# Interleaved feed-forward pair order, a smaller early set, chained residual loads, and a new raw-buffer layout and split final scaling in the down projection

A Trainium2 kernel in Tile, reviewed for correctness before it was run.

## The reference

~~~python
import jax, jax.numpy as jnp
from jax import lax
import numpy as np
D_MODEL = 1024
BATCH = 1
SEQ = 1024
DEPTH = 1
HEAD_DIM = 64
N_SWA_HEADS = 8
N_SWA_KV = 2
WINDOW = 128
BLOCK = 128
N_DSA_HEADS = 4
N_IDX_HEADS = 4
IDX_DIM = 64
TOPK_MAX = 256
N_MEM_HEADS = 4
MEM_LEN = 256
N_BRANCH = 3
D_FF = 4 * D_MODEL
ROPE_THETA = 10000.0
EPS = 1e-6
SWA_WIDTH = N_SWA_HEADS * HEAD_DIM
SWA_KV_WIDTH = N_SWA_KV * HEAD_DIM
DSA_WIDTH = N_DSA_HEADS * HEAD_DIM
MEM_WIDTH = N_MEM_HEADS * HEAD_DIM
IN_SPLITS = (SWA_WIDTH, SWA_KV_WIDTH, SWA_KV_WIDTH,
             DSA_WIDTH, HEAD_DIM, HEAD_DIM,
             N_IDX_HEADS * IDX_DIM, IDX_DIM, N_IDX_HEADS,
             MEM_WIDTH, N_BRANCH * D_MODEL)
D_IN = sum(IN_SPLITS)
kernel_name = "hybrid_swa_dsa_memory_gated_block"
def rmsnorm(x, g):
    xf = x.astype(jnp.float32)
    y = xf * lax.rsqrt(jnp.mean(xf * xf, axis=-1, keepdims=True) + EPS)
    return (y * g.astype(jnp.float32)).astype(x.dtype)
def rope(x, pos):
    half = x.shape[-1] // 2
    inv_freq = jnp.power(ROPE_THETA, -jnp.arange(half, dtype=jnp.float32) / half)
    ang = pos.astype(jnp.float32)[..., None] * inv_freq
    cos = jnp.cos(ang)[:, :, None, :].astype(x.dtype)
    sin = jnp.sin(ang)[:, :, None, :].astype(x.dtype)
    x1, x2 = x[..., :half], x[..., half:]
    return jnp.concatenate([x1 * cos - x2 * sin, x2 * cos + x1 * sin], axis=-1)
def sliding_window_attention(q, k, v, sinks):
    B, S, Hq, D = q.shape
    Hkv = k.shape[2]
    G = Hq // Hkv
    nb = S // BLOCK
    qb = q.reshape(B, nb, BLOCK, Hkv, G, D)
    def with_prev(t):
        tb = t.reshape(B, nb, BLOCK, Hkv, D)
        prev = jnp.concatenate([jnp.zeros_like(tb[:, :1]), tb[:, :-1]], axis=1)
        return jnp.concatenate([prev, tb], axis=2)
    kw, vw = with_prev(k), with_prev(v)
    scores = jnp.einsum("bnqkgd,bnskd->bnkgqs", qb, kw).astype(jnp.float32) * (D ** -0.5)
    qi = jnp.arange(BLOCK)[:, None]
    sj = jnp.arange(2 * BLOCK)[None, :]
    dist = qi + BLOCK - sj
    blk = jnp.arange(nb)[:, None, None]
    valid = (dist >= 0) & (dist < WINDOW) & ((blk > 0) | (sj >= BLOCK))
    scores = jnp.where(valid[None, :, None, None], scores, -jnp.inf)
    sink = jnp.broadcast_to(
        sinks.reshape(Hkv, G)[None, None, :, :, None, None].astype(jnp.float32),
        scores.shape[:-1] + (1,))
    probs = jax.nn.softmax(jnp.concatenate([scores, sink], axis=-1), axis=-1)[..., :-1]
    out = jnp.einsum("bnkgqs,bnskd->bnqkgd", probs.astype(vw.dtype), vw)
    return out.reshape(B, S, Hq * D)
def dsa_attention(q, k, v, q_idx, k_idx, w_idx):
    B, S = q.shape[:2]
    nb = S // BLOCK
    top_k = min(TOPK_MAX, S // 4)
    key_pos = jnp.arange(S)
    gather = jax.vmap(lambda t, i: t[i])
    def to_blocks(t):
        return jnp.moveaxis(t.reshape((B, nb, BLOCK) + t.shape[2:]), 1, 0)
    def block_fn(args):
        qb, qib, wb, blk = args
        qpos = blk * BLOCK + jnp.arange(BLOCK)
        rel = jax.nn.relu(jnp.einsum("bqhd,bsd->bqhs", qib, k_idx).astype(jnp.float32))
        iscore = jnp.einsum("bqhs,bqh->bqs", rel, wb.astype(jnp.float32))
        iscore = jnp.where(key_pos[None, None, :] <= qpos[None, :, None], iscore, -jnp.inf)
        _, sel = lax.top_k(iscore, top_k)
        kg = gather(k, sel)
        vg = gather(v, sel)
        s = jnp.einsum("bqhd,bqkd->bhqk", qb, kg).astype(jnp.float32) * (HEAD_DIM ** -0.5)
        s = jnp.where((sel <= qpos[None, :, None])[:, None], s, -jnp.inf)
        p = jax.nn.softmax(s, axis=-1)
        return jnp.einsum("bhqk,bqkd->bqhd", p.astype(vg.dtype), vg)
    out = lax.map(block_fn, (to_blocks(q), to_blocks(q_idx), to_blocks(w_idx), jnp.arange(nb)))
    return jnp.moveaxis(out, 0, 1).reshape(B, S, -1)
def memory_cross_attention(q, mem_k, mem_v):
    B, S = q.shape[:2]
    s = jnp.einsum("bqhd,bmhd->bhqm", q, mem_k).astype(jnp.float32) * (HEAD_DIM ** -0.5)
    p = jax.nn.softmax(s, axis=-1)
    return jnp.einsum("bhqm,bmhd->bqhd", p.astype(mem_v.dtype), mem_v).reshape(B, S, -1)
def setup_inputs(seed: int = 0) -> dict:
    key = jax.random.key(seed)
    ks = jax.random.split(key, 20)
    f32 = jnp.float32
    def nrm(k, shape, scale):
        return jax.random.normal(k, shape, f32) * scale
    def gain(k, shape):
        return 1.0 + 0.02 * jax.random.normal(k, shape, f32)
    return {
        "x": nrm(ks[0], (BATCH, SEQ, D_MODEL), 1.0),
        "mem": nrm(ks[1], (BATCH, MEM_LEN, D_MODEL), 1.0),
        "positions": jnp.broadcast_to(jnp.arange(SEQ, dtype=jnp.int32)[None], (BATCH, SEQ)),
        "g_mix": gain(ks[2], (DEPTH, D_MODEL)),
        "w_in": nrm(ks[3], (DEPTH, D_MODEL, D_IN), D_MODEL ** -0.5),
        "b_gate": nrm(ks[4], (DEPTH, N_BRANCH * D_MODEL), 0.01),
        "sinks": nrm(ks[5], (DEPTH, N_SWA_HEADS), 0.5),
        "g_mem": gain(ks[6], (DEPTH, D_MODEL)),
        "w_mem_kv": nrm(ks[7], (DEPTH, D_MODEL, 2 * MEM_WIDTH), D_MODEL ** -0.5),
        "w_proj_swa": nrm(ks[8], (DEPTH, SWA_WIDTH, D_MODEL), SWA_WIDTH ** -0.5),
        "w_proj_dsa": nrm(ks[9], (DEPTH, DSA_WIDTH, D_MODEL), DSA_WIDTH ** -0.5),
        "w_proj_mem": nrm(ks[10], (DEPTH, MEM_WIDTH, D_MODEL), MEM_WIDTH ** -0.5),
        "w_out": nrm(ks[11], (DEPTH, D_MODEL, D_MODEL), D_MODEL ** -0.5),
        "g_mlp": gain(ks[12], (DEPTH, D_MODEL)),
        "w_mlp_in": nrm(ks[13], (DEPTH, D_MODEL, D_FF), D_MODEL ** -0.5),
        "w_mlp_out": nrm(ks[14], (DEPTH, D_FF, D_MODEL), D_FF ** -0.5),
        "g_final": gain(ks[15], (D_MODEL,)),
    }
def reference(x, mem, positions, g_mix, w_in, b_gate, sinks, g_mem, w_mem_kv,
              w_proj_swa, w_proj_dsa, w_proj_mem, w_out, g_mlp, w_mlp_in, w_mlp_out,
              g_final):
    B, S, _ = x.shape
    M = mem.shape[1]
    split_points = np.cumsum(IN_SPLITS)[:-1].tolist()
    idx_scale = (N_IDX_HEADS ** -0.5) * (IDX_DIM ** -0.5)
    for l in range(DEPTH):
        h = rmsnorm(x, g_mix[l])
        proj = jnp.einsum("bsd,de->bse", h, w_in[l])
        (q_s, k_s, v_s, q_d, k_d, v_d, q_i, k_i, w_i, q_m, gate_logits) = jnp.split(
            proj, split_points, axis=-1)
        q_s = rope(q_s.reshape(B, S, N_SWA_HEADS, HEAD_DIM), positions)
        k_s = rope(k_s.reshape(B, S, N_SWA_KV, HEAD_DIM), positions)
        v_s = v_s.reshape(B, S, N_SWA_KV, HEAD_DIM)
        o_swa = sliding_window_attention(q_s, k_s, v_s, sinks[l])
        q_d = rope(q_d.reshape(B, S, N_DSA_HEADS, HEAD_DIM), positions)
        k_d = rope(k_d[:, :, None, :], positions)[:, :, 0]
        q_i = rope(q_i.reshape(B, S, N_IDX_HEADS, IDX_DIM), positions)
        k_i = rope(k_i[:, :, None, :], positions)[:, :, 0]
        o_dsa = dsa_attention(q_d, k_d, v_d, q_i, k_i, w_i * idx_scale)
        m = rmsnorm(mem, g_mem[l])
        mkv = jnp.einsum("bmd,de->bme", m, w_mem_kv[l]).reshape(B, M, 2, N_MEM_HEADS, HEAD_DIM)
        o_mem = memory_cross_attention(q_m.reshape(B, S, N_MEM_HEADS, HEAD_DIM),
                                       mkv[:, :, 0], mkv[:, :, 1])
        gates = jax.nn.sigmoid(gate_logits + b_gate[l]).reshape(B, S, N_BRANCH, D_MODEL)
        merged = (gates[:, :, 0] * jnp.einsum("bse,ed->bsd", o_swa, w_proj_swa[l])
                  + gates[:, :, 1] * jnp.einsum("bse,ed->bsd", o_dsa, w_proj_dsa[l])
                  + gates[:, :, 2] * jnp.einsum("bse,ed->bsd", o_mem, w_proj_mem[l]))
        x = x + jnp.einsum("bsd,de->bse", merged, w_out[l])
        h = rmsnorm(x, g_mlp[l])
        hid = jnp.square(jax.nn.relu(jnp.einsum("bsd,df->bsf", h, w_mlp_in[l])))
        x = x + jnp.einsum("bsf,fd->bsd", hid, w_mlp_out[l])
    return rmsnorm(x, g_final)
_drawn_inputs = setup_inputs
def setup_inputs(seed=0):
    import zlib
    import numpy as np
    out = dict(_drawn_inputs(seed))
    spreads = {}
    factors = {'g_mix': 6.439,
     'b_gate': 33.252,
     'sinks': 64.0,
     'g_mem': 8.0,
     'g_mlp': 9.455,
     'g_final': 8.06}
    for name, (base, spread) in spreads.items():
        noise = np.random.default_rng([zlib.crc32(name.encode()), seed]).standard_normal(out[name].shape)
        drawn = base * np.exp(spread * noise) if base else spread * noise
        out[name] = __import__('jax').numpy.asarray(drawn.astype(out[name].dtype))
    for name, factor in factors.items():
        out[name] = (out[name] * factor).astype(out[name].dtype)
    return out
~~~

## The kernel before

This version passed the check below.

Parts that the change does not touch are left out, as marked.

~~~python
import math
from functools import partial
from contextlib import ExitStack, contextmanager, nullcontext
import numpy as np
import concourse.bass as bass
import concourse.tile as tile
from concourse import mybir
from concourse._compat import with_exitstack
from concourse.masks import make_identity
F32 = mybir.dt.float32
F32R = mybir.dt.float32r
BF16 = mybir.dt.bfloat16
I32 = mybir.dt.int32
AF = mybir.ActivationFunctionType
ALU = mybir.AluOpType
AX = mybir.AxisListType
PSUM = bass.MemoryType.PSUM
DRAM = bass.MemoryType.DRAM
P = 128
D = 1024
S = 1024
NT = S // P
KT = D // P
HD = 64
MEM = 256
TOPK = 256
EPS = 1e-6
DFF = 4096
C_IDX, C_MEMQ, C_DSA, C_GATE = 1152, 1476, 768, 1732
NEG_BIG = -float(2.0 ** 117)
POS_BIG = float(2.0 ** 117)
DSA_AHEAD = 2
EARLY = 10
MERGE_WITH = (range(4), range(4, 6), range(6, 8), ())
GATE_ORDER = [*range(8), *range(16, 24), *range(8, 16)]
GATES_EARLY = 10
TK_GROUPS = (((2, 3, 4, 5), False), ((6, 7), True))
F32_MAX = float(np.finfo(np.float32).max)
RND = float(1.5 * 2 ** 23)
# ... lines 40 to 52 left out
):
# ... lines 54 to 60 left out
    @contextmanager
    def band(name):
        keep = tc.cur_priority
        tc.cur_priority = bands[name]
# ... lines 65 to 68 left out
    dram = ctx.enter_context(tc.tile_pool(name="dram", bufs=1, space=DRAM))
    o_d = [dram.tile([2, P, S], F32, name=f"o_d{i}") for i in range(4)]
    g_d = [dram.tile([P, S], F32, name=f"g_d{i}") for i in range(3 * KT)]
    NPAIR = DFF // (2 * P)
    hid_d = [[dram.tile([P, 4, 512], F32, name=f"hid_d{i}_{q}") for q in range(NPAIR // 4)] for i in range(7)]
    p1_d = [dram.tile([P, 512], F32, name=f"p1_d{i}") for i in range(EARLY)]
    base = ctx.enter_context(tc.tile_pool(name="base", bufs=1))
    base.tile([P, 24], F32, name="pad")
    ident_r = base.tile([P, P], F32R, name="ident")
    ident = ident_r.bitcast(F32)
    def act_copy(o, i):
        nc.scalar.activation(o, i, AF.Copy)
    def big_tiles(pool, nm):
        hi = pool.tile([P, KT, S], F32R, tag="big_hi", name=f"{nm}_hi")
        lo = pool.tile([P, KT, S], F32R, tag="big_lo", name=f"{nm}_lo")
        return hi, lo
    def split_load(slots, shape, srcs, nm, lo_engine):
        pitch = list(shape[:-1]) + [-(-shape[-1] // 64) * 64]
        raw, hi, lo = (pool.tile(pitch, dt, tag=tag, name=f"{part}_{nm}", bufs=bufs)[..., :shape[-1]]
                       for (pool, tag, bufs), dt, part in zip(slots, (F32, F32R, F32R), ("raw", "hi", "lo")))
        for (sl, src) in srcs:
            nc.sync.dma_start(raw if sl is None else raw[sl], src)
        act_copy(hi, raw)
        lo_engine.tensor_tensor(lo, raw, hi.bitcast(F32), op=ALU.subtract)
        return hi, lo
    late = {"pool": None, "n": 0}
    def load_unit(src, nm, lo_engine, shape=(P, KT, P), prio="w"):
        srcs = src if isinstance(src, list) else [(None, src)]
        slots = [(base, "st_raw", 1), (base, "st_hi", 2), (base, "st_lo", 2)]
        if late["pool"]:
            if late["n"] % 2 == 1:
                slots[0] = (late["pool"], "w3_raw", 1)
            if late["n"] % 3 == 2:
                slots[1:] = [(late["pool"], "w3_hi", 1), (late["pool"], "w3_lo", 1)]
            late["n"] += 1
        with band(prio):
            return split_load(slots, shape, srcs, nm, lo_engine)
    def rsqrt_newton(pool, ss, n, nm, acc=None):
        hv = pool.tile([P, n], F32, tag="nr_hv", name=f"hv_{nm}")
        v = pool.tile([P, n], F32, tag="nr_v", name=f"v_{nm}")
        y = pool.tile([P, n], F32, tag="nr_y", name=f"y_{nm}")
        t = pool.tile([P, n], F32, tag="nr_t", name=f"t_{nm}")
        if acc is None:
            nc.vector.tensor_scalar(v, ss, 1.0 / D, EPS, op0=ALU.mult, op1=ALU.add)
        else:
            nc.vector.scalar_tensor_tensor(v, ss, 1.0 / D, acc, op0=ALU.mult, op1=ALU.add)
        nc.vector.tensor_scalar(hv, v, -0.5, None, op0=ALU.mult)
        yi = y.bitcast(I32)
# ... lines 117 to 125 left out
        return y
    def mm3(ps, st_hi, st_lo, mv_hi, mv_lo, first, last):
        nc.tensor.matmul(ps, st_hi, mv_hi, start=first, stop=False)
        nc.tensor.matmul(ps, st_hi, mv_lo, start=False, stop=False)
        nc.tensor.matmul(ps, st_lo, mv_hi, start=False, stop=last)
    ctxB = ExitStack()
    bigA = ctxB.enter_context(tc.tile_pool(name="bigA", bufs=1, side="right", reuse_waits="tile"))
    hT_hi, hT_lo = big_tiles(bigA, "hT")
    ctxA = ExitStack()
    A = ctxA.enter_context(tc.tile_pool(name="A", bufs=1, side="right", reuse_waits="tile"))
    ctxA2 = ExitStack()
    A2 = ctxA2.enter_context(tc.tile_pool(name="A2", bufs=1, reuse_waits="tile"))
    ctxP = ExitStack()
    psA = ctxP.enter_context(tc.tile_pool(name="psA", bufs=1, space=PSUM))
    def tr_bank(nm):
        return psA.tile([P, 512], F32, tag="trsc", name=f"tr_{nm}", bufs=4)
    def sc_bank(nm):
        return psA.tile([P, 512], F32, tag="trsc", name=f"sc_{nm}", bufs=4)
    def pv_bank(nm):
        return psA.tile([P, 512], F32, tag="pv", name=f"pv_{nm}", bufs=1)
    def mm_bank(nm):
        return psA.tile([P, 512], F32, tag="mm", name=f"mm_{nm}", bufs=1)
    def gt_bank(nm):
        return psA.tile([P, 512], F32, tag="gt", name=f"gt_{nm}", bufs=2)
    def p_tile(shape, nm, dt=F32):
        return A.tile(shape, dt, tag="P", name=f"P_{nm}", bufs=4)
    def norm_transpose(src, g, groups, dst_hi, dst_lo, nm, x_tile, t0=0):
        for group in groups:
            xs, ss = [], A2.tile([P, group], F32, tag="n_ss", name=f"ss_{nm}{t0}", bufs=2)
            for j in range(group):
# ... lines 156 to 158 left out
                junk = A2.tile([P, D], BF16, tag="rl", name=f"j_{nm}{t}", bufs=2)
# ... lines 160 to 196 left out
    A2.tile([P, 16], F32, name="pad2")
    ident_f = A2.tile([P, P], F32, tag="rl", name="ident_f", bufs=2)
    make_identity(nc, ident_f)
    act_copy(ident_r, ident_f)
    def load_g():
        g_t = A2.tile([P, D], F32, tag="cum", name="g_mix_t")
# ... lines 203 to 211 left out
    sink8 = A2.tile([P, 8], F32, name="sink8")
    nc.sync.dma_start(sink8, sinks[0].partition_broadcast(P))
    nc.vector.tensor_scalar(sink8, sink8, 8.0, None, op0=ALU.mult)
    invf = A.tile([P, 32], F32, tag="o_sb", name="invf", bufs=2)
# ... lines 216 to 225 left out
    pos = A2.tile([P, NT], F32, name="pos")
    nc.vector.tensor_copy(pos, tpc[:, 0:NT])
    bgate = A.tile([P, 32], F32, name="bgate")
    nc.vector.tensor_copy(bgate[:, :24], tpc[:, 32:56])
    cur_ok = A2.tile([P, P], I32, name="cur_ok")
# ... lines 231 to 233 left out
    c_mask = A.tile([P, 2 * P], BF16, name="c_mask")
# ... lines 235 to 237 left out
    ropeC = A2.tile([P, NT, 32], F32, name="ropeC")
    ropeS = A2.tile([P, NT, 2, 32], F32, name="ropeS")
# ... lines 240 to 255 left out
    def project(chunk, lhs, t, ncols, nm):
# ... lines 257 to 261 left out
        xs = A2.tile([P, ncols], F32, tag="xs", name=f"xs_{nm}", bufs=2)
        act_copy(xs, ps)
        return xs
    def rope(xs, nh, t, nm):
        v = xs[:, :nh * HD].rearrange("p (h two c) -> p h two c", two=2, c=32)
        a = A2.tile([P, nh, 2, 32], F32, tag="ropea", name=f"ra_{nm}", bufs=3)
        b = A2.tile([P, nh, 2, 32], F32, tag="ropeb", name=f"rb_{nm}", bufs=1)
# ... lines 269 to 274 left out
    def split_q(q, nm):
        qs = A2.tile([P, 4, 2, HD], F32R, tag="qs", name=f"qs_{nm}", bufs=2)
# ... lines 277 to 282 left out
        qT = A.tile([P, 4, P], F32R, tag="qT", name=f"qT_{nm}", bufs=4)
        act_copy(qT, tp.rearrange("p (h c) -> p h c", h=4))
        return qT
    def split_k(k, kT_dst, nm):
        ks = A2.tile([P, 2, 2, HD], F32R, tag="ks", name=f"ks_{nm}", bufs=2)
# ... lines 288 to 298 left out
    def kT_tile(nm):
        return A.tile([P, 2, S], F32R, tag="kT", name=f"kT_{nm}", bufs=2)
    def v_tile(nm):
        return A.tile([P, NT, 2, HD], F32R, tag="vt", name=f"v_{nm}", bufs=2)
# ... lines 303 to 305 left out
    def split_pT(tp, nm):
        n = tp.shape[-1]
        hi = A.tile([P, 512], F32R, tag="pT_hi", name=f"pTh_{nm}", bufs=2)[:, :n]
        lo = A.tile([P, 512], F32R, tag="pT_lo", name=f"pTl_{nm}", bufs=2)[:, :n]
# ... lines 310 to 312 left out
    def merge_o(pv, npair, ncol, parity_view, dst, nm):
        lo = A.tile([HD, 512], F32, tag="o_lo", name=f"olo_{nm}", bufs=1)
        n = 2 * npair * ncol
        act_copy(lo[:, :n], pv[HD:P, :n])
        ob = A.tile([P, npair, ncol], F32, tag="o_sb", name=f"o_{nm}", bufs=2)
# ... lines 318 to 323 left out
    def softmax_exp(pt, m4, n, nm, sink=None):
        nm4 = A.tile([P, 4], F32, tag="sm_n", name=f"nm_{nm}", bufs=2)
        den = A.tile([P, 4], F32, tag="sm_d", name=f"den_{nm}", bufs=2)
# ... lines 327 to 331 left out
        if sink is not None:
            es = A.tile([P, 4], F32, tag="sm_s", name=f"es_{nm}", bufs=2)
# ... lines 334 to 336 left out
        rd = A.tile([P, 4], F32, tag="sm_r", name=f"rd_{nm}", bufs=4)
# ... lines 338 to 354 left out
    isc = {t: A.tile([P, isc_n[t]], F32, name=f"isc{t}") for t in range(2, NT)}
    nc.gpsimd.memset(isc[6][:, 7 * P:], -F32_MAX)
    kiT = kT_tile("i")
    def idx_unit(t):
        st = {}
        def prep():
# ... lines 361 to 363 left out
            if t >= 2:
                st["w"] = wi = A2.tile([P, 4], F32, tag="wi", name=f"wi{t}", bufs=2)
                nc.vector.tensor_scalar(wi, xs[:, 320:324], 0.0625, None, op0=ALU.mult)
                st["q"] = split_q(r[:, 0:4, :], f"i{t}")
        def score():
# ... lines 369 to 373 left out
            for c0 in range(0, n, 512):
                w = min(512, n - c0)
                for h in range(4):
# ... lines 377 to 383 left out
                    else:
                        rl = A2.tile([P, 512], F32, tag="rl", name=f"rl{t}_{c0}_{h}", bufs=2)[:, :w]
# ... lines 386 to 394 left out
    def mem_tile(shape, nm):
        return A.tile(shape, F32, tag="kT", name=nm, bufs=2)
    def mem_T(k, cols):
        return [half[k // 4][:, k % 4, cols] for half in mkv["mT"]]
    def mem_norm(t):
        def prep():
            if t == 0:
                mkv["g"] = A2.tile([P, D], F32, tag="cum", name="g_mem_t")
# ... lines 403 to 410 left out
    def mem_kv(part):
        def prep():
            if part == 0:
                mkv["k"] = kT_tile("m")
            else:
                mkv["v"] = A.tile([P, 2, 4, 2, HD], F32R, tag="vt", name="vm", bufs=2)
# ... lines 417 to 436 left out
    def topk(grp, on_act):
        gn = f"tk{grp[0]}"
        ng = len(grp)
        def sm(nm_, dt):
            return A2.tile([P, ng], dt, tag=f"tk_{nm_}{grp[0]}", name=f"{gn}_{nm_}")
        cand, flip, cnt = sm("c", I32), sm("x", I32), sm("n", F32)
        cand_f = cand.bitcast(F32)
        jk = A2.tile([P, S], BF16, tag="rl", name=f"{gn}_jk", bufs=2)
# ... lines 445 to 462 left out
    def select(grp, thr, cnt, on_act):
        gn = f"sl{grp[0]}"
        for j, t in enumerate(grp):
            n = isc_n[t]
            T, c1 = thr[:, j:j + 1], cnt[:, j:j + 1]
            le = A2.tile([P, S], BF16, tag="rl", name=f"{gn}_le{t}", bufs=2)[:, :n]
            eqb = A2.tile([P, S], BF16, tag="rl", name=f"{gn}_eq{t}", bufs=2)[:, :n]
            cum = A2.tile([P, S], F32, tag="cum", name=f"{gn}_cum{t}")[:, :n]
            if on_act:
                mn = A2.tile([P, 1], F32, tag="tk_mn", name=f"{gn}_mn{t}")
                up = A2.tile([P, 1], I32, tag="tk_up", name=f"{gn}_up{t}")
# ... lines 474 to 480 left out
            need = A2.tile([P, 1], F32, tag="tk_need", name=f"{gn}_nd{t}", bufs=2)
# ... lines 482 to 493 left out
    def mem_unit(th, hp):
        st = {}
        def prep():
# ... lines 497 to 502 left out
            for j in range(2):
                qT = A.tile([P, 4, P], F32R, tag="qT", name=f"qT_m{th}{hp}{j}", bufs=4).rearrange("p h c -> p (h c)")
# ... lines 505 to 508 left out
        def score():
            for tp_ in range(2):
                nm = f"m{th}{tp_}_{hp}"
                pt = p_tile([P, 2, 2, MEM], nm)
                m4 = A.tile([P, 4], F32, tag="sm_m", name=f"m_{nm}", bufs=2)
# ... lines 514 to 553 left out
    def swa_unit(g, t):
# ... lines 555 to 568 left out
        def score():
            kT, qT = swa[g][1], st["q"]
            pt = p_tile([P, 4, P], nm)
            m4 = A.tile([P, 4], F32, tag="sm_m", name=f"m_{nm}", bufs=2)
# ... lines 573 to 588 left out
        def attend():
# ... lines 590 to 598 left out
            if t:
                for i, src in enumerate(parts):
                    cur = A.tile([P, 512], F32R, tag=("pT_hi", "pT_lo")[i], name=f"pTc{i}_{nm}", bufs=2)
# ... lines 602 to 625 left out
    def dsa_unit(t, hp):
# ... lines 627 to 634 left out
        def score():
            bias = isc[t] if t >= 2 else c_mask[:, 2 * P - n:]
            m4 = A.tile([P, 4], F32, tag="sm_m", name=f"m_{nm}", bufs=2)
            mp = A.tile([P, 2], F32, tag="sm_p", name=f"mp_{nm}", bufs=2)
            pts = []
            for j in range(2):
                h = 2 * hp + j
                if (2 * t + hp) % 3 == 2:
                    if "p" not in dsa:
                        dsa["p"] = A.tile([P, 2, S], F32, tag="kT", name="P_dsa", bufs=2)
# ... lines 645 to 659 left out
        def attend():
# ... lines 661 to 663 left out
            for b0 in range(0, nb, 2):
# ... lines 665 to 673 left out
                for i in range(bs):
# ... lines 675 to 677 left out
                    nc.tensor.matmul(pv, vv, lo[:, sl], start=(b == 0), stop=False)
                    nc.tensor.matmul(pv, vv, hi[:, sl], start=False, stop=(b == nb - 1))
            merge_o(pv, 1, P, "p (a two q) -> p a two q",
                    o_d[2][hp:hp + 1, :, t * P:(t + 1) * P].rearrange("a p q -> p a q"), nm)
# ... lines 682 to 687 left out
    for i, j in enumerate(GATE_ORDER):
        c0 = C_GATE + j * P
        hi, lo = load_unit(w_in[:, c0:c0 + P].rearrange("(k p) c -> p k c", p=P), f"g{j}", nc.gpsimd, prio="gate" if i < 2 else "w")
        banks = [gt_bank(f"g{j}_{h}") for h in range(2)]
        for h in range(2):
            sl = slice(h * 512, (h + 1) * 512)
            for k in range(KT):
                mm3(banks[h], hi[:, k], lo[:, k], hT_hi[:, k, sl], hT_lo[:, k, sl], k == 0, k == KT - 1)
        for h in range(2):
            with band("w"):
                gs = A.tile([P, 512], F32, tag="gs", name=f"gs{j}_{h}", bufs=2)
                if i < GATES_EARLY:
                    nc.scalar.activation(gs, banks[h], AF.Sigmoid, bias=bgate[:, j:j + 1])
                else:
                    nc.vector.tensor_scalar(gs, banks[h], bgate[:, j:j + 1], None, op0=ALU.add)
                nc.sync.dma_start(g_d[j][:, h * 512:(h + 1) * 512], gs)
    tc.cur_priority = bands["tail"]
    X2 = ctx.enter_context(tc.tile_pool(name="X2", bufs=1, reuse_waits="tile"))
    ctxC = ExitStack()
    C = ctxC.enter_context(tc.tile_pool(name="C", bufs=1, reuse_waits="tile"))
    part = X2.tile([P, KT, S], F32, tag="x2", name="part")
    oT_hi, oT_lo = big_tiles(bigA, "oT")
    def load_o(i, h, part_):
        sl = slice(h * 512, (h + 1) * 512)
        raw = C.tile([P, 2, 512], F32, tag=f"w3_{part_}", name=f"oraw{i}{h}", bufs=1)
        nc.sync.dma_start(raw, o_d[i][:, :, sl].rearrange("a p c -> p a c"))
        for a in range(2):
            e = 2 * i + a
            act_copy(oT_hi[:, e, sl], raw[:, a])
            nc.vector.tensor_tensor(oT_lo[:, e, sl], raw[:, a], oT_hi[:, e, sl].bitcast(F32), op=ALU.subtract)
    def gated(br, d, h, ps):
        gt = C.tile([P, 512], F32, tag="gl", name=f"gl{d}{h}{br}", bufs=6)
        nc.sync.dma_start(gt, g_d[br * KT + d][:, h * 512:(h + 1) * 512])
        if GATE_ORDER.index(br * KT + d) >= GATES_EARLY:
            nc.scalar.activation(gt, gt, AF.Sigmoid)
        nc.vector.tensor_tensor(gt, gt, ps, op=ALU.mult)
        return gt
    def branch(ps, hi, lo, e0, ne, u0, h):
        sl = slice(h * 512, (h + 1) * 512)
        for i in range(ne):
            mm3(ps, hi[:, u0 + i], lo[:, u0 + i], oT_hi[:, e0 + i, sl], oT_lo[:, e0 + i, sl], i == 0, i == ne - 1)
    def proj_src(br, d):
        return w_proj[br][:, d * P:(d + 1) * P].rearrange("(k p) c -> p k c", p=P)
    for h in range(2):
        for i, part_ in ((0, "raw"), (1, "hi"), (3, "lo")):
            load_o(i, h, part_)
    late["pool"] = C
    for d in range(KT):
        hi, lo = load_unit([((slice(None), slice(0, 4)), proj_src(0, d)), ((slice(None), slice(4, 6)), proj_src(2, d))],
                           f"p{d}", nc.gpsimd, (P, 6, P))
        for h in range(2):
            ps0, ps2 = gt_bank(f"p0_{d}{h}"), (gt_bank, mm_bank)[d > 5](f"p2_{d}{h}")
            branch(ps0, hi, lo, 0, 4, 0, h)
            branch(ps2, hi, lo, 6, 2, 4, h)
            t0, t2 = gated(0, d, h, ps0), gated(2, d, h, ps2)
            nc.gpsimd.tensor_tensor(part[:, d, h * 512:(h + 1) * 512], t0, t2, op=ALU.add)
    ctxA.close()
    ctxP.close()
    ctxG = ExitStack()
    G = ctxG.enter_context(tc.tile_pool(name="G", bufs=1, side="right", reuse_waits="tile"))
    psB = ctx.enter_context(tc.tile_pool(name="psB", bufs=1, space=PSUM, reuse_waits="tile"))
    def mb_bank(nm):
        return psB.tile([P, 512], F32, tag="mm", name=f"mb_{nm}", bufs=6)
    def tb_bank(nm):
        return psB.tile([P, 512], F32, tag="tp", name=f"tb_{nm}", bufs=2)
    mg_hi, mg_lo = big_tiles(G, "mg")
    for h in range(2):
        load_o(2, h, "raw")
    p1 = {}
    def merge_unit(h, d):
        sl = slice(h * 512, (h + 1) * 512)
        if d % 4 == 0:
            p1[h] = load_unit(w_proj[1][:, d * P:(d + 4) * P].rearrange("(k p) c -> p k c", p=P),
# ... lines 761 to 764 left out
        t1 = gated(1, d, h, ps1)
        nc.gpsimd.tensor_tensor(t1, t1, part[:, d, sl], op=ALU.add)
        act_copy(mg_hi[:, d, sl], t1)
        nc.vector.tensor_tensor(mg_lo[:, d, sl], t1, mg_hi[:, d, sl].bitcast(F32), op=ALU.subtract)
    def out_part(tg, n, banks, kp):
        cs = slice(n * 512, (n + 1) * 512)
        hi, lo = load_unit(w_out[kp * 2 * P:(kp + 1) * 2 * P, cs].rearrange("(k p) c -> p k c", p=P),
                           f"wo{tg}{n}{kp}", (nc.vector, nc.gpsimd)[tg], (P, 2, 512))
        todo = [(i, kk_, part_) for i in range(4) for kk_ in range(2) for part_ in range(3)]
        if kp < KT // 2 - 1:
            todo.sort(key=lambda v: v[2] == 2)
        for (i, kk_, part_) in todo:
            k = 2 * kp + kk_
            st = (mg_hi, mg_lo, mg_hi)[part_][:, k, (4 * tg + i) * P:(4 * tg + i + 1) * P]
            nc.tensor.matmul(banks[i], st, (hi, hi, lo)[part_][:, kk_], start=(k == 0 and part_ == 0),
                             stop=(k == KT - 1 and part_ == 2))
    for d in range(KT):
        merge_unit(0, d)
    def load_x(tg, n):
        with band("w"):
            for t in range(4 * tg, 4 * tg + 4):
                nc.sync.dma_start(x2[:, t, n * 512:(n + 1) * 512], x[t * P:(t + 1) * P, n * 512:(n + 1) * 512])
    first_banks = [mb_bank(f"o00{i}") for i in range(4)]
    for kp in range(KT // 2):
        out_part(0, 0, first_banks, kp)
        for d in MERGE_WITH[kp]:
            merge_unit(1, d)
        if kp == 2:
            x2 = X2.tile([P, NT, D], F32, tag="x2", name="x2")
            load_x(0, 0)
    ctxC.close()
    X3 = ctx.enter_context(tc.tile_pool(name="X3", bufs=1, reuse_waits="tile"))
    late["pool"], late["n"] = X3, 0
    h2_hi, h2_lo = big_tiles(bigA, "h2T")
    H1, H2 = slice(0, 512), slice(512, S)
# ... lines 800 to 803 left out
    braw = [X3.tile([P, 4, 512], F32, tag="braw", name=f"braw{half}", bufs=2) for half in range(2)]
    g2 = X3.tile([P, D], F32, tag="gvec", name="g_mlp_t")
    nc.sync.dma_start(g2, g_mlp[0].partition_broadcast(P))
    def scale_half(half, o, i, r, g):
        if half == 0:
            nc.vector.scalar_tensor_tensor(o, i, r, g, op0=ALU.mult, op1=ALU.mult)
        else:
            nc.scalar.activation(o, i, AF.Copy, scale=r)
            nc.gpsimd.tensor_tensor(o, o, g, op=ALU.mult)
    def split(hi, lo, raw, engine):
        act_copy(hi, raw)
        engine.tensor_tensor(lo, raw, hi.bitcast(F32), op=ALU.subtract)
    ctxM = ExitStack()
    for tg in range(2):
        ss = X3.tile([P, 2, 16], F32, tag="n_ss4", name=f"ss2_{tg}", bufs=2)[:, :, :4]
        for n in range(2):
            cs = slice(n * 512, (n + 1) * 512)
            banks = [mb_bank(f"o{tg}{n}{i}") for i in range(4)] if tg or n else first_banks
            for kp in range(KT // 2 if tg or n else 0):
                if kp == 2:
                    load_x(tg, n)
                out_part(tg, n, banks, kp)
            with band("crit"):
                for i in range(4):
                    t = 4 * tg + i
                    nc.vector.tensor_tensor(x2[:, t, cs], banks[i], x2[:, t, cs], op=ALU.add)
                    jk = X3.tile([P, 512], BF16, tag="junk", name=f"jk2_{t}{n}")
                    nc.scalar.activation(jk, x2[:, t, cs], AF.Square, accum_out=ss[:, n, i:i + 1])
        if tg:
            ctxG.close()
            M = ctxM.enter_context(tc.tile_pool(name="M", bufs=1, side="right", reuse_waits="tile"))
            T2, T3, T4 = ([M.tile([P, 4, 512], F32R, tag=f"{nm}_{part_}", name=f"{nm}_{part_}") for part_ in ("hi", "lo")]
                          for nm in ("T2", "T3", "T4"))
        with band("crit"):
            nc.vector.tensor_tensor(ss[:, 0], ss[:, 0], ss[:, 1], op=ALU.add)
            r = rsqrt_newton(X3, ss[:, 0], 4, f"h2_{tg}")
            for i in range(4):
                t = 4 * tg + i
                ts = slice(i * P, (i + 1) * P)
                xn = X3.tile([P, D], F32, tag="xn", name=f"xn{t}", bufs=2)
                tps = []
                for half in range(2):
                    hs = slice(half * 512, (half + 1) * 512)
                    scale_half(half, xn[:, hs], x2[:, t, hs], r[:, i:i + 1], g2[:, hs])
                    tp = tb_bank(f"h2{t}{half}")
                    for k in range(4):
                        nc.tensor.transpose(tp[:, k * P:(k + 1) * P],
                                            xn[:, (4 * half + k) * P:(4 * half + k + 1) * P], ident)
                    tpv = tp.rearrange("p (k c) -> p k c", k=4)
                    tps.append(tpv)
                    if tg == 0:
                        hi, lo = (v[:, :, ts] for v in (B11, B21)[half])
                        split(hi, lo, tpv, nc.vector)
                        act_copy(braw[half][:, :, ts], tpv)
                if tg:
                    t1, t4 = (b[:, :, ts] for b in braw)
                    t2, t3 = (xn[:, v].rearrange("p (k c) -> p k c", k=4) for v in (H1, slice(512, D)))
                    hi, lo = (v[:, :, ts] for v in N22)
                    nc.scalar.activation(hi, tps[1], AF.Copy, scale=-1.0)
                    nc.scalar.activation(t3, tps[0], AF.Copy)
                    nc.vector.tensor_tensor(t1, tps[0], t1, op=ALU.subtract)
                    nc.vector.tensor_tensor(t2, tps[1], t1, op=ALU.subtract)
                    nc.vector.scalar_tensor_tensor(lo, tps[1], -1.0, hi.bitcast(F32), op0=ALU.mult, op1=ALU.subtract)
                    nc.vector.scalar_tensor_tensor(t3, tps[1], -1.0, t3, op0=ALU.mult, op1=ALU.add)
                    nc.vector.tensor_tensor(t4, t4, t2, op=ALU.subtract)
                    for dst, src, e in ((T2, t2, nc.vector), (T3, t3, nc.vector), (T4, t4, nc.gpsimd), (T1, t1, nc.vector)):
                        split(*(v[:, :, ts] for v in dst), src, e)
    def product(ps, w, mv):
        for k in range(4):
            mm3(ps, w[0][:, k], w[1][:, k], mv[0][:, k], mv[1][:, k], k == 0, k == 3)
    def halves(u):
        return [tuple(v[:, 4 * i:4 * i + 4] for v in u) for i in range(2)]
    wcol = [w_mlp_in[:, f * P:(f + 1) * P].rearrange("(k p) c -> p k c", p=P) for f in range(2 * NPAIR)]
    for c in range(EARLY):
        a11, a12 = halves(load_unit(wcol[2 * c], f"wi{2 * c}", nc.vector))
        ps1, ps2 = mb_bank(f"ep{c}"), mb_bank(f"eq{c}")
        st = M.tile([P, 2, 512], F32, tag="stg", name=f"st{c}", bufs=2)
        product(ps1, a11, B11)
        act_copy(st[:, 0], ps1)
        product(ps2, a12, B21)
        nc.vector.tensor_tensor(st[:, 1], ps2, st[:, 0], op=ALU.add)
        nc.scalar.activation(st[:, 1], st[:, 1], AF.Relu)
        nc.scalar.activation(st[:, 1], st[:, 1], AF.Square)
        with band("w"):
            nc.sync.dma_start(p1_d[c], st[:, 0])
            nc.sync.dma_start(hid_d[0][c // 4][:, c % 4], st[:, 1])
    ring = {"n": 0}
    def up_unit(raw, nm, cols=slice(0, KT)):
        n = cols.stop - cols.start
        if n == KT:
            i = ring["n"] % 3
            ring["n"] += 1
            (pool, tag, bufs) = ((base, "st", 2), (base, "st", 2), (X3, "w3", 1))[i]
        else:
            pool, tag, bufs = M, "ud", 1
        hi, lo = (pool.tile([P, n, P], F32R, tag=f"{tag}_{part_}", name=f"{part_}_{nm}", bufs=bufs) for part_ in ("hi", "lo"))
        split(hi, lo, raw[:, cols], nc.vector)
        return hi, lo
    def load_pair(c):
        add = partial(nc.gpsimd.tensor_tensor, op=ALU.add)
        lo4, hi4 = slice(0, 4), slice(4, 8)
        r0 = (base, X3)[c % 2].tile([P, KT, P], F32, tag=("st_raw", "w3_raw")[c % 2], name=f"r0_{c}")
        r1 = X3.tile([P, KT, P], F32, tag="xn", name=f"r1_{c}", bufs=2)
        r2 = X3.tile([P, KT, P], F32, tag="xn", name=f"r2_{c}", bufs=2)
        r3 = X3.tile([P, KT, P], F32, tag="gvec", name=f"r3_{c}")
        nc.sync.dma_start(r3[:, lo4], wcol[2 * c + 1][:, lo4])
        nc.sync.dma_start(r2[:, hi4], wcol[2 * c + 1][:, hi4])
        nc.sync.dma_start(r0, wcol[2 * c])
        add(r2[:, lo4], r3[:, lo4], r2[:, hi4])
        add(r1[:, lo4], r2[:, lo4], r0[:, lo4])
        add(r1[:, hi4], r0[:, lo4], r3[:, lo4])
        add(r3[:, hi4], r0[:, hi4], r1[:, lo4])
        s2, s3 = halves(up_unit(r1, f"s23_{c}"))
        a11, a12 = halves(up_unit(r0, f"a1_{c}")) if c >= EARLY else (None, None)
        s1, a22 = halves(up_unit(r2, f"s1_{c}"))
        s4 = up_unit(r3, f"s4_{c}", hi4)
        return a11, a12, a22, s1, s2, s3, s4
    def up_pair(c):
        with band("w"):
            a11, a12, a22, s1, s2, s3, s4 = load_pair(c)
        h = X3.tile([P, 4, 512], F32, tag="braw", name=f"hid{c}", bufs=2)
        n_bank = [0]
        def times(w, mv):
            n_bank[0] += 1
            ps = (tb_bank if n_bank[0] % 4 == 0 else mb_bank)(f"u{c}_{n_bank[0]}")
            product(ps, w, mv)
            return ps
        c11, c12, c21, c22 = (h[:, i] for i in range(4))
        vadd = partial(nc.vector.tensor_tensor, op=ALU.add)
        def square(v, scale=1.0):
            nc.scalar.activation(v, v, AF.Relu, scale=scale)
            nc.scalar.activation(v, v, AF.Square)
        def out_block(k, v):
            with band("w"):
                nc.sync.dma_start(hid_d[k][c // 4][:, c % 4], v)
        last = c == NPAIR - 1
        m6 = times(s2, T2)
        if last:
            m7, m4 = times(s3, T3), times(a22, T4)
        if c >= EARLY:
            act_copy(c11, times(a11, B11))
        else:
            with band("w"):
                nc.sync.dma_start(c11, p1_d[c])
        nc.vector.tensor_tensor(c12, m6, c11, op=ALU.subtract)
        vadd(c22, m7 if last else times(s3, T3), c12)
        if c >= EARLY:
            vadd(c11, times(a12, B21), c11)
            square(c11)
            out_block(0, c11)
        else:
            with band("w"):
                nc.sync.dma_start(c11, hid_d[0][c // 4][:, c % 4])
        vadd(c21, m4 if last else times(a22, T4), c22)
        m5 = times(s1, T1)
        vadd(c22, m5, c22)
        vadd(c12, m5, c12)
        square(h[:, 2:4])
        vadd(c12, times(s4, N22), c12)
        square(c12, -1.0)
        sub = partial(nc.gpsimd.tensor_tensor, op=ALU.subtract)
        ta, tb = (M.tile([P, 2, 512], F32, tag="stg", name=f"t{nm}{c}", bufs=2) for nm in ("a", "b"))
        out_block(1, c21)
        out_block(2, c22)
        sub(ta[:, 0], c12, c11)
        out_block(3, ta[:, 0])
        sub(ta[:, 1], c22, ta[:, 0])
        out_block(4, ta[:, 1])
        sub(tb[:, 0], c12, c22)
        out_block(5, tb[:, 0])
        sub(tb[:, 1], c21, ta[:, 1])
        out_block(6, tb[:, 1])
    for c in range(NPAIR):
        up_pair(c)
    ctxM.close()
    ctxB.close()
    E = ctx.enter_context(tc.tile_pool(name="E", bufs=1, side="right", reuse_waits="tile"))
    gf = X3.tile([P, D], F32, tag="gvec", name="g_final_t")
    w2 = w_mlp_out.rearrange("(c j p) d -> p c j d", j=2, p=P)
    n_raw, n_op, n_bank = [0], [0], [0]
    def w_block(i, j, c0):
        n = n_raw[0]
        n_raw[0] += 1
        pool, tag, bufs = (X3, "xn", 2) if n < 2 else ((base, "st_raw", 1), (X3, "w3_raw", 1))[n - 2] if n < 4 else (E, "wr", 14)
        raw = pool.tile([P, 2, 512], F32, tag=tag, name=f"wr{n}", bufs=bufs)
        nc.sync.dma_start(raw, w2[:, c0:c0 + 2, j - 1, (i - 1) * 512:i * 512])
        return raw
    def add(o, a, b):
        nc.gpsimd.tensor_tensor(o, a, b, op=ALU.add)
        return o
    def w_s31(c0):
        a11, a21, a22 = w_block(1, 1, c0), w_block(2, 1, c0), w_block(2, 2, c0)
        return add(a11, a11, a21), add(a21, a21, a22)
    def w_s24(c0):
        a21, a22, a11, a12 = w_block(2, 1, c0), w_block(2, 2, c0), w_block(1, 1, c0), w_block(1, 2, c0)
        s2 = add(a11, a11, add(a21, a21, a22))
        return s2, add(a12, a12, s2)
    def operands(raw_t, ws):
        ops = []
        par = n_op[0] % 2
        n_op[0] += 1
        for q, w in enumerate(ws):
            t4 = [E.tile([P, 2, 512], F32R, tag=f"{nm}{par}", name=f"{nm}{n_op[0]}_{q}", bufs=2) for nm in ("th", "tl", "sh", "sl")]
            split(t4[2], t4[3], w, nc.vector)
            split(t4[0], t4[1], raw_t[:, 2 * q:2 * q + 2], nc.vector)
            ops += [tuple(v[:, u] for v in t4) for u in range(2)]
        return ops
    def down_group(blocks, weights, evict):
        banks = []
        for _ in blocks:
            banks.append([])
            for i in range(4):
                n_bank[0] += 1
                banks[-1].append((tb_bank if n_bank[0] % 4 == 0 else mb_bank)(f"dn{n_bank[0]}"))
        for sc in range(NPAIR // 4):
            with band("w"):
                ws = [weights(4 * sc + 2 * q) for q in range(2)]
            for m, k in enumerate(blocks):
                with band("w"):
                    raw_t = X3.tile([P, 4, 512], F32, tag="braw", name=f"tr{k}_{sc}", bufs=2)
                    nc.sync.dma_start(raw_t, hid_d[k][sc])
                    ops = operands(raw_t, [w[m] for w in ws])
                for i in range(4):
                    tsl = slice(i * P, (i + 1) * P)
                    for u, (th, tl, sh, sl) in enumerate(ops):
                        mm3(banks[m][i], th[:, tsl], tl[:, tsl], sh, sl, sc == 0 and u == 0, sc == NPAIR // 4 - 1 and u == 3)
                    if sc == NPAIR // 4 - 1:
                        evict[m](i, banks[m][i])
    C1, C2 = H1, H2
    acc = E.tile([P, 4, 512], F32, tag="acc", name="acc")
    def xc(half, i, n):
        return x2[:, 4 * half + i, (C1, C2)[n]]
    def vacc(o, v, op=ALU.add):
        nc.vector.tensor_tensor(o, o, v, op=op)
    squares = {}
    def finish_half(t, n):
        if t not in squares:
            squares[t] = X3.tile([P, 2], F32, tag="n_ss", name=f"ss3_{t}", bufs=8)
        jk = X3.tile([P, 512], BF16, tag="junk", name=f"jk3_{t}{n}")
        nc.scalar.activation(jk, x2[:, t, (C1, C2)[n]], AF.Square, accum_out=squares[t][:, n:n + 1])
    def finish(t, pre):
        ss = squares[t]
        acc1 = X3.tile([P, 1], F32, tag="n_acc", name=f"acc_{t}", bufs=2)
        nc.vector.tensor_scalar(acc1, ss[:, 1 - pre:2 - pre], 1.0 / D, EPS, op0=ALU.mult, op1=ALU.add)
        r = rsqrt_newton(X3, ss[:, pre:pre + 1], 1, f"f_{t}", acc1)
        for n in range(2):
            cs = (C1, C2)[n]
            o = x2[:, t, cs]
            scale_half(n, o, o, r, gf[:, cs])
            nc.sync.dma_start(out[t * P:(t + 1) * P, cs], o)
    def e1(i, ps):
        act_copy(acc[:, i], ps)
        vacc(xc(0, i, 0), ps)
        vacc(xc(1, i, 0), acc[:, i])
    def e7(i, ps):
        nc.vector.tensor_tensor(acc[:, i], ps, acc[:, i], op=ALU.subtract)
    def e5(i, ps):
        vacc(xc(1, i, 1), ps)
        vacc(xc(1, i, 0), ps, ALU.subtract)
    def e6(i, ps):
        vacc(xc(1, i, 0), ps, ALU.subtract)
        nc.vector.tensor_tensor(acc[:, i], ps, acc[:, i], op=ALU.add)
        vacc(xc(1, i, 1), acc[:, i])
        vacc(xc(0, i, 1), acc[:, i])
        finish_half(4 + i, 1)
    def e3(i, ps):
        vacc(xc(1, i, 0), ps)
        finish_half(4 + i, 0)
        finish(4 + i, 0)
    def e4(i, ps):
        vacc(xc(0, i, 1), ps)
        finish_half(i, 1)
    def e2(i, ps):
        vacc(xc(0, i, 0), ps)
        finish_half(i, 0)
        finish(i, 0)
    with band("w"):
        nc.sync.dma_start(gf, g_final.partition_broadcast(P))
    down_group([0], lambda c0: (w_block(1, 1, c0),), [e1])
    down_group([5, 3], w_s31, [e7, e5])
    down_group([4, 2], w_s24, [e6, e3])
    down_group([6], lambda c0: (w_block(2, 2, c0),), [e4])
    down_group([1], lambda c0: (w_block(1, 2, c0),), [e2])
_INS = ["x", "mem", "positions", "g_mix", "w_in", "b_gate", "sinks", "g_mem", "w_mem_kv",
        "w_proj_swa", "w_proj_dsa", "w_proj_mem", "w_out", "g_mlp", "w_mlp_in", "w_mlp_out", "g_final"]
_OUTS = [((1, S, D), "float32")]
def kernel(**inputs):
    import concourse.bacc as _bacc
    from concourse.bass_utils import run_bass_kernel_spmd as _run
    nc = _bacc.Bacc("TRN2", target_bir_lowering=False, num_devices=1, dynamic_dma_scratch_size=1024)
    arrays, args = {}, []
    for name in _INS:
        a = np.ascontiguousarray(inputs[name])
        arrays[f"in_{name}_dram"] = a
        args.append(nc.dram_tensor(f"in_{name}_dram", a.shape, mybir.dt.from_np(a.dtype), kind="ExternalInput").ap())
    inv_freq = (10000.0 ** (-np.arange(32) / 32)).astype(np.float32)
    arrays["in_inv_freq_dram"] = inv_freq
    args.append(nc.dram_tensor("in_inv_freq_dram", inv_freq.shape, F32, kind="ExternalInput").ap())
    for i, (shape, dtype) in enumerate(_OUTS):
        args.append(nc.dram_tensor(f"out_{i}_dram", shape, mybir.dt.from_np(np.dtype(dtype)), kind="ExternalOutput").ap())
    with tile.TileContext(nc, schedule_with_timeline_sim=True) as tc:
        kernel_body(tc, *args)
    r = _run(nc, [arrays], core_ids=[0])
    return r.results[0]["out_0_dram"]
~~~

## The change

The change smooths the feed-forward half of the block. Pairs whose first product was computed early alternate with pairs that still need it, and the hidden blocks and the rows of `w_mlp_out` follow the same permutation. Some hidden-block stores move to the scalar DMA queue, and each residual load is held back behind the previous block by a one-column copy. The down projection gets separate raw-activation and raw-weight buffers of the same total size. The final gain for the first four token tiles is applied ahead of the row scale, which shortens the tail.

~~~diff
--- before.py
+++ after.py
@@ -29,9 +29,10 @@
 C_IDX, C_MEMQ, C_DSA, C_GATE = 1152, 1476, 768, 1732
 NEG_BIG = -float(2.0 ** 117)
 POS_BIG = float(2.0 ** 117)
 DSA_AHEAD = 2
-EARLY = 10
+EARLY = 8
+PAIRS = [8 * (i % 2) + i // 2 for i in range(16)]
 MERGE_WITH = (range(4), range(4, 6), range(6, 8), ())
 GATE_ORDER = [*range(8), *range(16, 24), *range(8, 16)]
 GATES_EARLY = 10
 TK_GROUPS = (((2, 3, 4, 5), False), ((6, 7), True))
@@ -781,8 +782,12 @@
     for d in range(KT):
         merge_unit(0, d)
     def load_x(tg, n):
         with band("w"):
+            if tg or n:
+                q = 2 * tg + n - 1
+                old = x2[:, 4 * (q // 2):4 * (q // 2) + 4, q % 2 * 512:q % 2 * 512 + 1]
+                nc.vector.tensor_copy(x2[:, 4 * tg:4 * tg + 4, n * 512:n * 512 + 1], old)
             for t in range(4 * tg, 4 * tg + 4):
                 nc.sync.dma_start(x2[:, t, n * 512:(n + 1) * 512], x[t * P:(t + 1) * P, n * 512:(n + 1) * 512])
     first_banks = [mb_bank(f"o00{i}") for i in range(4)]
     for kp in range(KT // 2):
@@ -819,9 +824,9 @@
         for n in range(2):
             cs = slice(n * 512, (n + 1) * 512)
             banks = [mb_bank(f"o{tg}{n}{i}") for i in range(4)] if tg or n else first_banks
             for kp in range(KT // 2 if tg or n else 0):
-                if kp == 2:
+                if kp == 0:
                     load_x(tg, n)
                 out_part(tg, n, banks, kp)
             with band("crit"):
                 for i in range(4):
@@ -885,9 +890,9 @@
         nc.scalar.activation(st[:, 1], st[:, 1], AF.Relu)
         nc.scalar.activation(st[:, 1], st[:, 1], AF.Square)
         with band("w"):
             nc.sync.dma_start(p1_d[c], st[:, 0])
-            nc.sync.dma_start(hid_d[0][c // 4][:, c % 4], st[:, 1])
+            nc.sync.dma_start(hid_d[0][PAIRS.index(c) // 4][:, PAIRS.index(c) % 4], st[:, 1])
     ring = {"n": 0}
     def up_unit(raw, nm, cols=slice(0, KT)):
         n = cols.stop - cols.start
         if n == KT:
@@ -932,12 +937,13 @@
         vadd = partial(nc.vector.tensor_tensor, op=ALU.add)
         def square(v, scale=1.0):
             nc.scalar.activation(v, v, AF.Relu, scale=scale)
             nc.scalar.activation(v, v, AF.Square)
-        def out_block(k, v):
-            with band("w"):
-                nc.sync.dma_start(hid_d[k][c // 4][:, c % 4], v)
-        last = c == NPAIR - 1
+        place = PAIRS.index(c)
+        def out_block(k, v, queue=nc.sync):
+            with band("w") if queue is nc.sync else nullcontext():
+                queue.dma_start(hid_d[k][place // 4][:, place % 4], v)
+        last = place == NPAIR - 1
         m6 = times(s2, T2)
         if last:
             m7, m4 = times(s3, T3), times(a22, T4)
         if c >= EARLY:
@@ -949,45 +955,71 @@
         vadd(c22, m7 if last else times(s3, T3), c12)
         if c >= EARLY:
             vadd(c11, times(a12, B21), c11)
             square(c11)
-            out_block(0, c11)
+            out_block(0, c11, nc.scalar)
         else:
             with band("w"):
-                nc.sync.dma_start(c11, hid_d[0][c // 4][:, c % 4])
+                nc.sync.dma_start(c11, hid_d[0][place // 4][:, place % 4])
         vadd(c21, m4 if last else times(a22, T4), c22)
         m5 = times(s1, T1)
         vadd(c22, m5, c22)
         vadd(c12, m5, c12)
         square(h[:, 2:4])
+        out_block(1, c21, nc.scalar)
+        out_block(2, c22, nc.scalar)
         vadd(c12, times(s4, N22), c12)
         square(c12, -1.0)
         sub = partial(nc.gpsimd.tensor_tensor, op=ALU.subtract)
         ta, tb = (M.tile([P, 2, 512], F32, tag="stg", name=f"t{nm}{c}", bufs=2) for nm in ("a", "b"))
-        out_block(1, c21)
-        out_block(2, c22)
         sub(ta[:, 0], c12, c11)
         out_block(3, ta[:, 0])
         sub(ta[:, 1], c22, ta[:, 0])
         out_block(4, ta[:, 1])
         sub(tb[:, 0], c12, c22)
         out_block(5, tb[:, 0])
         sub(tb[:, 1], c21, ta[:, 1])
         out_block(6, tb[:, 1])
-    for c in range(NPAIR):
+    for c in PAIRS:
         up_pair(c)
     ctxM.close()
     ctxB.close()
     E = ctx.enter_context(tc.tile_pool(name="E", bufs=1, side="right", reuse_waits="tile"))
     gf = X3.tile([P, D], F32, tag="gvec", name="g_final_t")
     w2 = w_mlp_out.rearrange("(c j p) d -> p c j d", j=2, p=P)
-    n_raw, n_op, n_bank = [0], [0], [0]
-    def w_block(i, j, c0):
+    n_raw, n_tr, n_op, n_bank = [0], [0], [0], [0]
+    def e_tile(tag, nm, width=2, dt=F32, bufs=1):
+        return E.tile([P, width, 512], dt, tag=tag, name=nm, bufs=bufs)
+    def op_tiles(n):
+        return [[e_tile(f"{nm}{n % 2}", f"{nm}{n}_{q}", dt=F32R, bufs=2) for nm in ("th", "tl", "sh", "sl")] for q in range(2)]
+    first = {"t": [e_tile(f"tr{n}", f"tr_{n}", 4) for n in range(2)], "op": [op_tiles(0)]}
+    first["w"] = [e_tile("wa", "wr4", bufs=4)]
+    first["op"].append(op_tiles(1))
+    acc = e_tile("acc", "acc", 4)
+    def raw_t_tile(nm):
+        n = n_tr[0]
+        n_tr[0] += 1
+        if n < 2:
+            return first["t"][n]
+        if n % 5 < 3:
+            return e_tile(f"tr{n % 5}", nm, 4)
+        return X3.tile([P, 4, 512], F32, tag="braw", name=nm, bufs=2)
+    def raw_w_tile():
         n = n_raw[0]
         n_raw[0] += 1
-        pool, tag, bufs = (X3, "xn", 2) if n < 2 else ((base, "st_raw", 1), (X3, "w3_raw", 1))[n - 2] if n < 4 else (E, "wr", 14)
-        raw = pool.tile([P, 2, 512], F32, tag=tag, name=f"wr{n}", bufs=bufs)
-        nc.sync.dma_start(raw, w2[:, c0:c0 + 2, j - 1, (i - 1) * 512:i * 512])
+        nm = f"wr{n}"
+        if n < 4:
+            pool, tag, bufs = ((X3, "xn", 2), (X3, "xn", 2), (base, "st_raw", 1), (X3, "w3_raw", 1))[n]
+        elif n == 4:
+            return first["w"][0]
+        elif (n - 4) % 3 == 2:
+            pool, tag, bufs = base, ("st_hi", "st_lo")[n % 2], 2
+        else:
+            return e_tile(("wa", "wb")[(n - 4) % 12 > 5], nm, bufs=4)
+        return pool.tile([P, 2, 512], F32, tag=tag, name=nm, bufs=bufs)
+    def w_block(i, j, c0):
+        raw = raw_w_tile()
+        nc.sync.dma_start(raw, w2[:, c0 // 2::8, j - 1, (i - 1) * 512:i * 512])
         return raw
     def add(o, a, b):
         nc.gpsimd.tensor_tensor(o, a, b, op=ALU.add)
         return o
@@ -999,12 +1031,11 @@
         s2 = add(a11, a11, add(a21, a21, a22))
         return s2, add(a12, a12, s2)
     def operands(raw_t, ws):
         ops = []
-        par = n_op[0] % 2
+        n = n_op[0]
         n_op[0] += 1
-        for q, w in enumerate(ws):
-            t4 = [E.tile([P, 2, 512], F32R, tag=f"{nm}{par}", name=f"{nm}{n_op[0]}_{q}", bufs=2) for nm in ("th", "tl", "sh", "sl")]
+        for w, (q, t4) in zip(ws, enumerate(first["op"][n] if n < 2 else op_tiles(n))):
             split(t4[2], t4[3], w, nc.vector)
             split(t4[0], t4[1], raw_t[:, 2 * q:2 * q + 2], nc.vector)
             ops += [tuple(v[:, u] for v in t4) for u in range(2)]
         return ops
@@ -1019,9 +1050,9 @@
             with band("w"):
                 ws = [weights(4 * sc + 2 * q) for q in range(2)]
             for m, k in enumerate(blocks):
                 with band("w"):
-                    raw_t = X3.tile([P, 4, 512], F32, tag="braw", name=f"tr{k}_{sc}", bufs=2)
+                    raw_t = raw_t_tile(f"tr{k}_{sc}")
                     nc.sync.dma_start(raw_t, hid_d[k][sc])
                     ops = operands(raw_t, [w[m] for w in ws])
                 for i in range(4):
                     tsl = slice(i * P, (i + 1) * P)
@@ -1029,9 +1060,8 @@
                         mm3(banks[m][i], th[:, tsl], tl[:, tsl], sh, sl, sc == 0 and u == 0, sc == NPAIR // 4 - 1 and u == 3)
                     if sc == NPAIR // 4 - 1:
                         evict[m](i, banks[m][i])
     C1, C2 = H1, H2
-    acc = E.tile([P, 4, 512], F32, tag="acc", name="acc")
     def xc(half, i, n):
         return x2[:, 4 * half + i, (C1, C2)[n]]
     def vacc(o, v, op=ALU.add):
         nc.vector.tensor_tensor(o, o, v, op=op)
@@ -1040,17 +1070,22 @@
         if t not in squares:
             squares[t] = X3.tile([P, 2], F32, tag="n_ss", name=f"ss3_{t}", bufs=8)
         jk = X3.tile([P, 512], BF16, tag="junk", name=f"jk3_{t}{n}")
         nc.scalar.activation(jk, x2[:, t, (C1, C2)[n]], AF.Square, accum_out=squares[t][:, n:n + 1])
-    def finish(t, pre):
+    def finish(t, pre, scaled=False):
         ss = squares[t]
         acc1 = X3.tile([P, 1], F32, tag="n_acc", name=f"acc_{t}", bufs=2)
         nc.vector.tensor_scalar(acc1, ss[:, 1 - pre:2 - pre], 1.0 / D, EPS, op0=ALU.mult, op1=ALU.add)
         r = rsqrt_newton(X3, ss[:, pre:pre + 1], 1, f"f_{t}", acc1)
         for n in range(2):
             cs = (C1, C2)[n]
             o = x2[:, t, cs]
-            scale_half(n, o, o, r, gf[:, cs])
+            if not scaled:
+                scale_half(n, o, o, r, gf[:, cs])
+            elif n == 0:
+                nc.vector.tensor_scalar(o, o, r, 1.0, op0=ALU.mult, op1=ALU.mult)
+            else:
+                nc.scalar.activation(o, o, AF.Copy, scale=r)
             nc.sync.dma_start(out[t * P:(t + 1) * P, cs], o)
     def e1(i, ps):
         act_copy(acc[:, i], ps)
         vacc(xc(0, i, 0), ps)
@@ -1072,12 +1107,14 @@
         finish(4 + i, 0)
     def e4(i, ps):
         vacc(xc(0, i, 1), ps)
         finish_half(i, 1)
+        nc.gpsimd.tensor_tensor(xc(0, i, 1), xc(0, i, 1), gf[:, C2], op=ALU.mult)
     def e2(i, ps):
         vacc(xc(0, i, 0), ps)
         finish_half(i, 0)
-        finish(i, 0)
+        nc.gpsimd.tensor_tensor(xc(0, i, 0), xc(0, i, 0), gf[:, C1], op=ALU.mult)
+        finish(i, 0, True)
     with band("w"):
         nc.sync.dma_start(gf, g_final.partition_broadcast(P))
     down_group([0], lambda c0: (w_block(1, 1, c0),), [e1])
     down_group([5, 3], w_s31, [e7, e5])
~~~

## The check

The check is the build for the chip, then a run in the instruction-level simulator with its race detector on. The run must end, and the outputs must be finite and agree with the reference within bounds. The ways it can end:

A. it passes
B. a data race: two accesses to the same memory (SBUF, PSUM or DRAM) that nothing orders, a PSUM bank conflict among them
C. a semaphore race: a wait that different increments can meet, or an increment or clear that is not ordered with a wait and can change what the wait sees
D. deadlock or hang: instructions wait on each other for ever, whether the build finds the cycle, the simulator stops, or the run times out
E. NaN or inf turns up in an output or on the way
F. wrong values: finite, but they differ from the reference by more than the check allows
G. a read of memory that was never written or still holds another tile's data, or an access out of bounds
H. the build refuses the kernel: no space, an operand or instruction that the hardware rules do not allow, or a check of the builder such as low-precision accumulation
I. the chip stops the program with an error

## The review, before the run

**Pair permutation.** `PAIRS` is 0, 8, 1, 9, …, 7, 15. All `hid_d` accesses in the up phase use the place: the early store uses `PAIRS.index(c)`, and `out_block` and the reload of `c11` use `place`. The down phase reads whole tiles `hid_d[k][sc]`, so slots 4sc+2q and the next one hold pairs c0/2 and c0/2+8. `w2[:, c0 // 2::8, …]` selects those two; at c0 = 14 it gives 7 and 15. Safe if a stepped open slice follows NumPy, which the shown code does not use elsewhere.

**EARLY = 8.** `p1_d` has 8 tiles, and pairs 8 to 15 take the `c >= EARLY` path with `B11` and `B21` still live. `last` is still pair 15, now through place 15. Bank use of a pair on either path is unchanged.

**Up-phase slots.** A pair takes two or three ring units from three slots (`st` twice, `w3` once), so any three in a row are distinct. `r0` now uses `st_raw` twice and then `w3_raw` twice. That costs overlap, but each earlier `r0` has its last reader in its own `load_pair`, so there is no cycle.

**Stores on the scalar queue.** `c11` is stored after its square. `c21` and `c22` are stored after `square(h[:, 2:4])`, and nothing writes them later. Tile orders the DMA after the ACT results and holds the `braw` slot until the DMA has read it.

**load_x.** For (tg,n) = (0,1), (1,0), (1,1), q is 0, 1, 2. The source column is in the block just finished, so it is written and finite. The destination column is then overwritten by the x DMA, a write-after-write that Tile tracks, and the residual add follows. In the tg = 0 normalisation, `x2` is only read. Calling it at kp 0 touches only unused quarters of `x2`; the `part` tile was already replaced at `load_x(0, 0)`.

**Space in E.** Before: 14×4 KiB raw, 64 KiB operands, 8 KiB `acc`, 128 KiB in all. Now: `tr0`–`tr2` 24, `wa` and `wb` 32, operands 64, `acc` 8, again 128 KiB. The `braw`, `xn`, `st_raw`, `w3_raw`, `st_hi` and `st_lo` tiles fit their existing slots at 8 or 4 KiB.

**Raw-weight slots.** From n = 4 the tags repeat every 12: four `wa`, four `wb`, two `st_hi`, two `st_lo`. The most one `sc` takes is 8 tiles, in `w_s24`. Once the tags repeat, tile n therefore waits at most on an earlier tile of its tag, whose last reader is the split of an earlier `sc`. No wait points forward.

**Raw activations and operands.** Reuse distance is five over `tr0`, `tr1`, `tr2` and two `braw`, each released by its own `operands` call. Operand parity is as before. Tiles made ahead in `first` never exceed their `bufs`, and each is written in full before it is read.

**Finish.** `e4` is the last addition to `xc(0,i,1)`, and `e2` is the last to `xc(0,i,0)`. In both, the Square reads before the GpSimd multiply by `gf`, a tracked write-after-read. `finish(i, 0, True)` then multiplies by `r` only, so the result is x·g·r. Each column of `squares` is filled before the gain of its own half. The second-half tiles keep the old path.

**Numerics.** Only the accumulation order and the order of two final multiplies change. The gain stays out of the mean square.

**PSUM.** The bank tags, counts and start/stop flags are unchanged.

Least trust: the stepped slice in `w_block`, then the raw-slot rotation that borrows from `base`.

A 86%, B 2%, C 1%, D 4%, E 1%, F 2%, G 1%, H 3%, I 0%.

Forecast: A

## The result

The version passed the check. It also gave the right result on a Trainium2 chip.

## Which parts matter

Each of these was run through the same check:

- the change without its part at lines 953 to 967 (from `out_block(0, c11)`) of the kernel before: gave wrong values ("output 0 (1, 1024, 1024): relative error 5.544e-01 (under 2e-2 is asked for); farthest at (0, 194, 569): 29.207639694213867 for -1.2605749368667603")

## Why

**The pair permutation.** Place p now holds pair `PAIRS[p]`: 0, 8, 1, 9, …, 7, 15. Four places must agree on it.

- The early store uses `hid_d[0][PAIRS.index(c) // 4][:, PAIRS.index(c) % 4]`.
- The loop's stores use `hid_d[k][place // 4][:, place % 4]`.
- The reload of `c11` uses `hid_d[0][place // 4][:, place % 4]`.
- The weights use `w2[:, c0 // 2::8, …]`. With c0 = 4·sc + 2q this takes pairs 2·sc + q and 2·sc + q + 8, which are exactly the pairs at places c0 and c0 + 1.

The run with the lines from `out_block(0, c11)` left out decides the third place. There the reload goes back to `hid_d[0][c // 4][:, c % 4]`, while the early store still writes slot 2c. Pair 1 then reads slot 1, which holds pair 8, and pair 2 reads slot 2, which holds pair 1. Only pair 0 still reads its own block.

Each slot read this way has already been written. Even slots are filled in the early phase. An odd slot c is filled at place c, before pair c runs at place 2c. The result is therefore finite and wrong, with a reported relative error of 5.544e-01.

The wrong `c11` enters `sub(ta[:, 0], c12, c11)`, and so blocks 3, 4 and 6. Blocks 4 and 6 reach `xc(0, i, 1)` through `e6` and `e4`. The farthest element, row 194 and column 569, lies there: token tile 1, second column half.

The same left-out part also undoes the queue change and the move of the stores of `c21` and `c22`. Neither changes which bytes go where, so the index explains the failure; the parts were not separated by a run.

**The weight slice.** Keeping `c0:c0 + 2` would multiply hidden blocks by other pairs' rows and give finite wrong values. That was not run.

**Raw-weight slots.** From the fifth tile on, the tags repeat every 12: four `wa`, four `wb`, two `st_hi`, two `st_lo`, each matching its `bufs`. One `sc` takes at most 8 tiles, so a tile does not wait for a reader in its own `sc`; before the first repeat a borrowed slot waits for readers of the up phase. A rotation shorter than one `sc` needs could make a later load wait for a reader behind it in code order. That was not run.

**Final scaling.** In `e4` and `e2`, `finish_half` takes the squares before the multiply by `gf`, and no later group adds to that column half. `finish(i, 0, True)` then applies only `r`. Multiplying by `gf` first would put the gain into the mean square. That was not run.

**Residual loads.** The one-column copy in `load_x` reads a block that earlier steps have written. The `x` load then overwrites the copied column, and Tile orders that write after the copy. The residual add comes after both. Its value is therefore harmless, and it only delays the load.

**Not settled.** No run isolates the new buffer layout, the split scaling, the copy in `load_x` or the scalar-queue stores. Whether any of them makes the kernel faster is not shown.

## On a chip

This version also gave the right result on a Trainium2 chip, so for the inputs of that run the question is closed. A simulator pass alone would be no proof for the chip. The Trainium skill's page "DMA: Bandwidth & Descriptors" says that the ordering a kernel author has between two DMAs is a wait on the completion semaphore, the same queue being no substitute, and this holds as well now that the stores of hidden blocks leave from two queues. No timing on the chip is shown.

## The review in hindsight

The forecast was right. The step that decided it was the check that every user of the permuted layout agrees: "All `hid_d` accesses in the up phase use the place: the early store uses `PAIRS.index(c)`, and `out_block` and the reload of `c11` use `place`." The run whose left-out lines put the reload back to `c`, together with the queue change and the moved stores, supports this. The review also matched the weight slice to the slot pairs, down to "at c0 = 14 it gives 7 and 15".

Two small flaws remain. The stepped slice was left conditional, "Safe if a stepped open slice follows NumPy", and ranked least trusted; the pass settles it for this slice, and the wrong values shown came with the old index of the reload from `hid_d` instead.

The claim about slot reuse, "whose last reader is the split of an earlier `sc`", is not exact. In `w_s24`, `a21` and `a22` are last read by a GpSimd `add`. The conclusion stands, because that add also belongs to an earlier `sc`.

## What to carry to other kernels

When a loop order or storage order is permuted, list every store, every reload and every matching operand slice, and check with two or three real indices that all use the same map. A reload left on the old index can hit slots that are already written, as here, so the result is finite and wrong with no read of unwritten memory to give it away. Index 0 proves little, because a permutation often leaves it in place; try the second and third entries.
